# A change to a kernel

A Trainium2 kernel in raw Bass. Each change is traced through the code before it is run; then its result is given, and at the end why.

## The inputs

From the reference program:

~~~python
D_MODEL = 1024
BATCH = 1
SEQ = 128
DEPTH = 4
DEC_BATCH = 1
DEC_SEQ = 256
PAST_LEN = 128
GRID_W = 64
N_MIXERS = 4
Q_BLOCK = 128
RMS_EPS = 1e-6
ROPE_THETA = 10000.0
NEG_INF = -1e30
D_FF = 2816
FFN_RES = 0.5
N_MOD = 9
HEAD_DIM = 64
A_HEADS = 16
A_KV_HEADS = 4
A_WINDOW = 128
B_HEADS = 16
B_KV_HEADS = 4
C_HEADS = 16
C_Q_RANK = 384
C_KV_RANK = 256
C_NOPE = 64
C_ROPE = 32
C_V = 64
C_QK = C_NOPE + C_ROPE
D_HEADS = 16
NA_ROWS = 8
NA_COLS = 16
NA_QCOLS = 16
NA_KCOLS = 2 * NA_COLS
N_A = (DEPTH + 3) // 4
N_B = (DEPTH + 2) // 4
N_C = (DEPTH + 1) // 4
N_D = DEPTH // 4
kernel_name = 'hybrid_diffusion_interleaved_step'
~~~

The reference program's inputs, by name, type and shape:

~~~text
x_prompt: float32 [1, 128, 1024]
x_sample: float32 [1, 256, 1024]
cache_a_k: float32 [1, 1, 128, 4, 64]
cache_a_v: float32 [1, 1, 128, 4, 64]
cache_b_k: float32 [1, 1, 128, 4, 64]
cache_b_v: float32 [1, 1, 128, 4, 64]
cache_c_kv: float32 [1, 1, 128, 256]
cache_c_krope: float32 [1, 1, 128, 32]
cache_d_k: float32 [1, 1, 128, 16, 64]
cache_d_v: float32 [1, 1, 128, 16, 64]
c: float32 [1, 1024]
c_ctx: float32 [1024]
mod_w: float32 [4, 1024, 9216]
mod_b: float32 [4, 9216]
norm_ff1: float32 [4, 1024]
norm_mix: float32 [4, 1024]
norm_ff2: float32 [4, 1024]
ff1_w_gu: float32 [4, 1024, 5632]
ff1_w_down: float32 [4, 2816, 1024]
ff2_w_gu: float32 [4, 1024, 5632]
ff2_w_down: float32 [4, 2816, 1024]
a_w_qkv: float32 [1, 1024, 1536]
a_q_norm: float32 [1, 64]
a_k_norm: float32 [1, 64]
a_sink: float32 [1, 16]
a_w_o: float32 [1, 1024, 1024]
b_w_qkv: float32 [1, 1024, 1536]
b_q_norm: float32 [1, 64]
b_k_norm: float32 [1, 64]
b_w_o: float32 [1, 1024, 1024]
c_w_down: float32 [1, 1024, 672]
c_q_lnorm: float32 [1, 384]
c_kv_lnorm: float32 [1, 256]
c_w_uq: float32 [1, 384, 1536]
c_w_ukv: float32 [1, 256, 2048]
c_q_norm: float32 [1, 96]
c_k_norm: float32 [1, 96]
c_w_o: float32 [1, 1024, 1024]
d_w_qkv: float32 [1, 1024, 3072]
d_q_norm: float32 [1, 64]
d_k_norm: float32 [1, 64]
d_rpb: float32 [1, 16, 15, 31]
d_w_o: float32 [1, 1024, 1024]
~~~

## The kernel

This version passes the check below. Parts that the changes do not touch are left out, as marked.

~~~python
from contextlib import ExitStack
import numpy as np
import concourse.bass as bass
from concourse import mybir
ALU = mybir.AluOpType
ACT = mybir.ActivationFunctionType
AX = mybir.AxisListType
F32 = mybir.dt.float32
F32R = mybir.dt.float32r
P = 128
D = 1024
KD = D // P
N_CTX = 128
N_LAT = 256
N_TOK = N_CTX + N_LAT
TT = N_TOK // P
N_PAST = 128
D_FF = 2816
KF = D_FF // P
DEPTH = 4
N_STAGE = 3 * DEPTH
HD = 64
# ... lines 23 to 27 left out
C_Q_RANK, C_KV_RANK, C_ROPE, C_NOPE = 384, 256, 32, 64
KQ, KC = C_Q_RANK // P, C_KV_RANK // P
C_QK = C_NOPE + C_ROPE
C_DOWN = C_Q_RANK + C_KV_RANK + C_ROPE
NA_ROWS, NA_COLS = 8, 16
RPB_R, RPB_C = 2 * NA_ROWS - 1, 2 * NA_COLS - 1
RPB_PAD = GRID_W - NA_COLS
RPB_W = RPB_C + 2 * RPB_PAD
RMS_EPS = 1e-6
ROPE_THETA = 10000.0
NEG = -1e30
FFN_RES = 0.5
GU_STEPS = KF
GU_CHUNK = KD * 2 * P
DN_STEPS = KD
DN_CHUNK = KF * P
WO_STEPS = KD // 2
WO_CHUNK = KD * 2 * P
QKV_W = 384
QKV_CHUNK = KD * QKV_W
QKT_BANKS = (2, 4, 0, 1)
C_BANKS = ((0, 1, 2), (3, 6, 7))
CT_BANKS = (0, 1, 2, 3, 5)
C_DOWN_COLS = (C_Q_RANK, C_KV_RANK + C_ROPE)
C_UQ_W, C_UKV_W = 2 * C_QK, 2 * 2 * HD
# ... lines 53 to 64 stand in the diff
B_PT = (6, 7)
GROUPS = {"A": 4, "B": 4, "C": 8, "D": 8}
HPG = {"A": 4, "B": 4, "C": 2, "D": 2}
KVPG = {"A": 1, "B": 1, "C": 2, "D": 2}
def stage_kind(s):
    return "ABCD"[(s // 3) % 4] if s % 3 == 1 else "F"
def chunk_base():
# ... lines 72 to 74 left out
    for s in range(N_STAGE):
        assert base[-1] % 2 == 0
# ... lines 77 to 86 stand in the diff
    return B_O[pair if HPG[kind] > 2 else g % 2]
def proj_bank(g, t):
# ... lines 89 to 91 left out
class Count:
    def __init__(self, sem, start=0):
        self.sem, self.n, self.at = sem, start, {}
    def mark(self, key, times=1):
        self.at[key] = self.n
        self.n += times
    def after(self, key, i=0):
        return self.at[key] + i + 1
class Chain:
    def __init__(self, eng, s):
        self.eng, self.sem, self.base, self.per, self.i, self.local = eng, s, 0, 0, None, 0
# ... lines 103 to 105 left out
    def link(self, ins):
        ins.then_inc(self.sem, 1)
        self.local += 1
        self.eng.wait_ge(self.sem, self.value())
# ... lines 110 to 120 left out
def build(nc, a, out):
    with ExitStack() as ctx:
        def sb(name, shape, dt=F32):
            return ctx.enter_context(nc.sbuf_tensor(name, shape, dt))[:]
        def sem(name):
            return ctx.enter_context(nc.semaphore(name))
        ps = ctx.enter_context(nc.psum_tensor("ps", [P, 8, 512], F32))[:]
        x = sb("x", [P, KD, N_TOK])
# ... lines 129 to 146 stand in the diff
        ssq = sb("ssq", [P, N_TOK])
        sq = [sb(f"sq{i}", [P, N_TOK]) for i in range(2)]
        rstd = sb("rstd", [P, 4])
        msq = sb("msq", [P, 4])
        diag = sb("diag", [P, TT, P])
        tmp = [sb(f"tmp{i}", [P, N_TOK]) for i in range(2)]
        cond_in = sem("cond_in")
        x_in = sem("x_in")
# ... lines 155 to 170 stand in the diff
        ssq_ready = Count(sem("ssq_ready"), 1)
        silu_ready = Count(sem("silu_ready"))
# ... lines 173 to 210 left out
        kv_out = sem("kv_out")
        pe_step, act_step, dve_step, pool_step = (sem(n) for n in ("pe_step", "act_step", "dve_step", "pool_step"))
        first_unit, kv_sent, n_kv = {}, {}, 0
# ... lines 214 to 259 left out
        tiles = {}
        for kind in "FABCD":
            with ExitStack() as own:
                def part(name, shape, dt=F32):
# ... lines 264 to 275 stand in the diff
                v["p"] = [part(f"p{i}", [P, 512]) for i in range(3)]
                v["pt"] = [part(f"pt{i}", [P, 512]) for i in range(2)]
# ... lines 278 to 303 left out
                else:
# ... lines 305 to 324 left out
                    if kind == "D":
                        v["bias"] = [part(f"bias{i}", [P, 2, 6, GRID_W]) for i in range(2)]
# ... lines 327 to 334 stand in the diff
            "C": ["g", "gd", "cos", "sin", "cache", "kr"],
            "D": ["g", "mask", "ck", "cv"],
# ... lines 337 to 341 left out
        w_dram = {"gu": a["ffn_gu"], "dn": a["ffn_dn"]}
# ... lines 343 to 351 left out
        def width(s, c):
            if c == CB[s + 1] - CB[s]:
                return width(s + 1, 0) if s + 1 < N_STAGE else 0
            if stage_kind(s) == "F":
                return GU_CHUNK if c < GU_STEPS else DN_CHUNK
# ... lines 357 to 422 stand in the diff
                        load_w(CB[s] + c - c % 2, c % 2, n, src)
            sp.wait_ge(x_updated.sem, x_updated.after(N_STAGE - 1, KD - 1))
            sp.dma_start(out["y"], x[:]).then_inc(out_done, 16)
            sp.wait_ge(out_done, 16)
        @block.gpsimd
        def _(pool):
# ... lines 429 to 431 left out
            chain = Chain(pool, pool_step)
            chain.base = 2
            def power(dst, src, ready, key, done):
                pool.wait_ge(ready.sem, ready.after(key))
                n = src.shape[1]
                pool.tensor_tensor(dst, src, neghalf[:, 0:n], ALU.pow).then_inc(done.sem, 1)
            def scale_heads(s, g):
# ... lines 439 to 441 left out
                if kind != "C":
# ... lines 443 to 445 left out
                    pool.tensor_tensor(v["nrm"].rearrange("p t (h d) -> p t h d", h=nh), raw,
                                       r.to_broadcast([P, TT, nh, HD]), ALU.mult).then_inc(head_scaled.sem, 1)
                    return
                regions = ((slice(0, TT), slice(0, 2), 6, 0), (slice(0, 4), slice(2, 4), 8, 6))
                for i, (t, h, n, at) in enumerate(regions):
                    r = v["hrs"][:, at:at + n].rearrange("p (t h) -> p t h", h=2).unsqueeze(3)
                    z = v["cat"][g % 2][:, t, h, :]
                    chain.link(pool.tensor_tensor(z, z, r.to_broadcast([P, n // 2, 2, C_QK]), ALU.mult))
                    gain = v["g"][:, i, :].unsqueeze(1).unsqueeze(1).to_broadcast([P, n // 2, 2, C_QK])
                    ins = pool.tensor_tensor(z, z, gain, ALU.mult)
# ... lines 456 to 482 stand in the diff
                def load_bias(g):
                    if g >= 2:
                        pool.wait_ge(qkt_made.sem, qkt_made.after((s, g - 1)))
                    for rl in range(2):
                        for h in range(2):
                            src = a["d_rpb"]
                            at = ((2 * g + h) * RPB_R + 5 - rl) * RPB_W
# ... lines 490 to 496 left out
                def rotary_key(g):
                    for h in (2, 3):
                        ins = pool.tensor_copy(v["cat"][g % 2][:, :, h, C_NOPE:C_QK], v["kr"][:])
                    ins.then_inc(kr_ready.sem, 1)
                if kind == "C":
# ... lines 502 to 507 left out
                    for name, src in (("new_c_kv", v["cdn"][:, 0, C_Q_RANK:C_Q_RANK + C_KV_RANK]),
                                      ("new_c_krope", v["cdn"][:, 0, C_Q_RANK + C_KV_RANK:C_DOWN])):
                        pool.dma_start(out[name], src).then_inc(kv_out, 16)
                for g in range(GROUPS[kind]):
# ... lines 512 to 519 left out
                    if kind != "C":
                        kw = KVPG[kind] * HD
                        pool.wait_ge(qn_ready.sem, qn_ready.after((s, g)))
                        pool.dma_start(out[f"new_{kind.lower()}_k"][:, g * kw:(g + 1) * kw],
                                       v["qn"][:, 0, HPG[kind] * HD:HPG[kind] * HD + kw]).then_inc(kv_out, 16)
                        pool.dma_start(out[f"new_{kind.lower()}_v"][:, g * kw:(g + 1) * kw],
                                       v["raw"][g % 3][:, 0, QKV_W - kw:QKV_W]).then_inc(kv_out, 16)
            pool.wait_ge(kv_out, kv_sent[N_STAGE - 1])
        @block.tensor
# ... lines 529 to 543 stand in the diff
                    mm = pe.matmul(ps[:, B_NORM, t:t + 1], ssq[:, t * P:(t + 1) * P], ones[:, 0:1],
                                   start=True, stop=True)
                mm.then_inc(stats_made.sem, 1)
# ... lines 547 to 549 left out
            def gu_first(s):
                pe.wait_ge(w_split_lo.sem, w_split_lo.after(s, 0))
                w = [q[0][:, 0:GU_CHUNK].rearrange("p (k u c) -> p k u c", k=KD, u=2) for q in (w_hi, w_lo)]
                for k in range(KD):
                    pe.wait_ge(h_ready.sem, h_ready.after(s, k))
                    for u in range(2):
                        for i, (lh, rh) in enumerate(((w[0], h_hi), (w[0], h_lo), (w[1], h_hi))):
                            mm = pe.matmul(ps[:, u, 0:N_TOK], lh[:, k, u, :], rh[:, k, :],
                                           start=(k == 0 and i == 0), stop=(k == KD - 1 and i == 2))
                mm.then_inc(w_used.sem, 1)
            def gu_step(s, j, par):
                pe.wait_ge(w_split_hi.sem, w_split_hi.after(s, j))
                pe.wait_ge(prod_ready.sem, prod_ready.at[s] + j - 1)
                w = [q[par][:, 0:GU_CHUNK].rearrange("p (k u c) -> p k u c", k=KD, u=2) for q in (w_hi, w_lo)]
                for u in range(2):
                    for k in range(KD):
                        for h in (h_hi, h_lo):
                            pe.matmul(ps[:, 2 * par + u, 0:N_TOK], w[0][:, k, u, :], h[:, k, :],
                                      start=(k == 0 and h is h_hi), stop=False)
                pe.wait_ge(w_split_lo.sem, w_split_lo.after(s, j))
                for u in range(2):
                    for k in range(KD):
                        mm = pe.matmul(ps[:, 2 * par + u, 0:N_TOK], w[1][:, k, u, :], h_hi[:, k, :],
                                       start=False, stop=(k == KD - 1))
                mm.then_inc(w_used.sem, 1)
            def dn_step(s, m, par, first=False):
                c = GU_STEPS + m
                pe.wait_ge(w_split_hi.sem, w_split_hi.after(s, c))
                pe.wait_ge(x_updated.sem, x_updated.at[s] + m - 1)
                if first:
                    pe.wait_ge(prod_ready.sem, prod_ready.after(s, GU_STEPS - 2))
                    pe.wait_ge(act_ready.sem, act_ready.after(s, KF - 3))
                for k in range(KF):
                    if first and k >= KF - 2:
                        pe.wait_ge(act_ready.sem, act_ready.after(s, k))
                    for y in (act_hi, act_lo):
                        pe.matmul(ps[:, par, 0:N_TOK], w_hi[par][:, k * P:(k + 1) * P],
                                  y[:, k * N_TOK:(k + 1) * N_TOK], start=(k == 0 and y is act_hi), stop=False)
                pe.wait_ge(w_split_lo.sem, w_split_lo.after(s, c))
                for k in range(KF):
                    mm = pe.matmul(ps[:, par, 0:N_TOK], w_lo[par][:, k * P:(k + 1) * P],
                                   act_hi[:, k * N_TOK:(k + 1) * N_TOK], start=False, stop=(k == KF - 1))
                mm.then_inc(w_used.sem, 1)
# ... lines 593 to 732 left out
            def compress(s):
                v = tiles["C"]
                for c in range(2):
# ... lines 736 to 738 left out
                    if c == 0:
# ... lines 740 to 746 left out
                        mm.then_inc(w_used.sem, 1)
                        continue
                    for t in range(TT):
                        mm = split_product(
# ... lines 751 to 753 left out
                    mm.then_inc(w_used.sem, 1)
                pe.wait_ge(c_norm_ready.sem, c_norm_ready.after("cq"))
                for n in range(KQ + KC):
                    for t in range(TT):
                        mm = pe.transpose(ps[:, CT_BANKS[n], t * P:(t + 1) * P],
                                          v["cdn"][:, t, n * P:(n + 1) * P], ident[:])
# ... lines 760 to 783 stand in the diff
                    dn_step(s, 0, 0, True)
                    dn_step(s, 1, 1)
                    with pe.Fori(1, DN_STEPS // 2) as pair:
# ... lines 787 to 819 left out
                for c in range(WO_STEPS):
# ... lines 821 to 824 left out
                    for b in range(2):
                        pe.wait_ge(x_updated.sem, x_updated.at[s] + 2 * c + b - 1)
                        at = lambda k: slice(k * 2 * P + b * P, k * 2 * P + (b + 1) * P)
                        mm = split_product(b, (0, N_TOK),
                                           lambda i, k: (w_hi, w_lo)[i][par][:, at(k)],
                                           lambda i, k: (v["oT_hi"], v["oT_lo"])[i][:, k, :], KD)
                        mm.then_inc(wo_half.sem if b == 0 else w_used.sem, 1)
        @block.scalar
        def _(act):
            chain = Chain(act, act_step)
            def split_hi(n, par, w):
                act.wait_ge(w_landed[par], landed(n))
                act.wait_ge(w_used.sem, n + par + 1)
                act.activation(w_hi[par][:, 0:w], w_raw[par][:, 0:w], ACT.Copy).then_inc(w_split_hi.sem, 1)
            def modulated_hi(s, k):
                act.wait_ge(xr_ready.sem, xr_ready.after(s, k))
                shift = mod[:, 3 * KD * (s % 3) + k, :]
# ... lines 842 to 876 stand in the diff
                square(s, m, par)
            def raw(s, g, t):
# ... lines 879 to 885 left out
                if t == 0 and g >= 3 and kind != "C":
                    act.wait_ge(kv_out, kv_sent[s, g - 2])
                bank = ps[:, proj_bank(g, t), :]
                if kind != "C":
                    act.activation(v["raw"][g % 3][:, t, :], bank[:, 0:QKV_W], ACT.Copy).then_inc(raw_ready.sem, 1)
# ... lines 891 to 949 left out
            def compress(s):
                v = tiles["C"]
                for c in range(2):
# ... lines 953 to 957 left out
                    for t in range(TT):
                        w = (C_Q_RANK, C_KV_RANK)[c]
                        chain.link(act.activation(v["junk"][:, 0:w], v["cdn"][:, t, at:at + w], ACT.Square,
                                                  accum_out=v["cms"][:, c, t:t + 1]))
                act.sem_inc(c_raw_ready, 1)
                for n in range(KQ + KC):
                    act.wait_ge(c_t_made, n + 1)
                    dst = v["cqT_hi"][:, n, :] if n < KQ else v["ckT_hi"][:, n - KQ, 0:N_TOK]
                    act.activation(dst, ps[:, CT_BANKS[n], 0:N_TOK], ACT.Copy).then_inc(c_hi_ready, 1)
                act.wait_ge(mixer_in, n_loads["C"])
                act.activation(v["ckT_hi"][:, :, N_TOK:N_TOK + N_PAST], v["cache"][:], ACT.Copy).then_inc(c_hi_ready, 1)
            def squares():
                for m in range(KD):
                    if m >= 2:
# ... lines 972 to 984 stand in the diff
            uu = 0
            for s in range(N_STAGE):
                for k in range(KD):
                    modulated_hi(s, k)
                kind = stage_kind(s)
# ... lines 990 to 1008 stand in the diff
                        for par in range(2):
                            dn_step(s, i + par, par, DN_CHUNK)
# ... lines 1011 to 1056 left out
        def _(dve):
            chain = Chain(dve, dve_step)
            for c in (w_split_lo, prod_ready, act_ready, x_updated):
                dve.sem_inc(c.sem, 2)
            dve.sem_inc(ssq_ready.sem, 1)
            def split_lo(n, par, w):
# ... lines 1063 to 1101 stand in the diff
                                  ALU.add).then_inc(ms_ready.sem, 1)
                dve.wait_ge(rstd_ready.sem, rstd_ready.after(s))
# ... lines 1104 to 1109 stand in the diff
                    dve.wait_ge(h_hi_ready.sem, h_hi_ready.after(s, k))
                    for c, (i, j) in enumerate(((0, P), (P, N_TOK))):
                        ins = dve.scalar_tensor_tensor(out=h_lo[:, k, i:j], in0=tmp[k % 2][:, i:j],
                                                       scalar=m[:, k, c:c + 1], in1=h_hi[:, k, i:j],
                                                       op0=ALU.add, op1=ALU.subtract)
                    ins.then_inc(h_ready.sem, 1)
                for k in range(KD):
# ... lines 1117 to 1119 left out
                    for c, (i, j) in enumerate(((0, P), (P, N_TOK))):
                        ins = dve.scalar_tensor_tensor(out=tmp[k % 2][:, i:j], in0=x[:, k, i:j],
                                                       scalar=m[:, KD + k, c:c + 1], in1=ps[:, B_NORM, i:j],
                                                       op0=ALU.mult, op1=ALU.mult)
                    ins.then_inc(xr_ready.sem, 1)
                low(KD - 2)
                low(KD - 1)
            def add_squares(s, m, par):
                dve.wait_ge(sq_ready.sem, sq_ready.after(s, m))
                dve.wait_ge(ssq_ready.sem, ssq_ready.at[s] + m)
                dve.tensor_tensor(ssq[:], ssq[:], sq[par][:], ALU.add).then_inc(ssq_ready.sem, 1)
            def residual(s, m, bank, done, val):
                dve.wait_ge(done, val)
                g = mod[:, 3 * KD * (s % 3):3 * KD * (s % 3 + 1), :]
                for c, (i, j) in enumerate(((0, P), (P, N_TOK))):
                    if isinstance(m, int):
                        xs, gate = x[:, m, i:j], g[:, 2 * KD + m, c:c + 1]
                    else:
                        xs = x[:, bass.ds(m, 1), i:j].rearrange("p o t -> p (o t)")
                        gate = g[:, bass.ds(2 * KD + m, 1), c:c + 1].rearrange("p o c -> p (o c)")
# ... lines 1140 to 1164 stand in the diff
                dve.wait_ge(rbc_made.sem, rbc_made.after(s))
                chain.link(dve.memset(ssq[:], 0.0))
# ... lines 1167 to 1253 left out
                v = tiles["D"]
                dve.wait_ge(bias_in[g % 2], 64 * (g // 2 + 1))
                b = v["bias"][g % 2].rearrange("p h d c -> p (h d) c")
                chain.link(dve.scalar_tensor_tensor(out=b, in0=b, scalar=1 / scale_of["D"],
                                                    in1=v["mask"][:].unsqueeze(1).to_broadcast([P, 12, GRID_W]),
                                                    op0=ALU.mult, op1=ALU.add))
# ... lines 1260 to 1315 left out
            def compress(s):
# ... lines 1317 to 1324 left out
                ins.then_inc(c_norm_ready.sem, 1)
# ... lines 1326 to 1328 left out
                for c, (i, j) in enumerate(((0, C_Q_RANK), (C_Q_RANK, C_Q_RANK + C_KV_RANK))):
                    for t in range(TT):
                        ins = dve.scalar_tensor_tensor(out=v["cdn"][:, t, i:j], in0=v["cdn"][:, t, i:j],
                                                       scalar=v["crs"][:, c, t:t + 1], in1=v["gd"][:, i:j],
                                                       op0=ALU.mult, op1=ALU.mult)
                ins.then_inc(c_norm_ready.sem, 1)
                for n in range(KQ + KC):
# ... lines 1336 to 1338 left out
                    dve.tensor_tensor(lo, ps[:, CT_BANKS[n], 0:N_TOK], hi, ALU.subtract).then_inc(c_t_ready, 1)
                dve.wait_ge(c_hi_ready, KQ + KC + 1)
# ... lines 1341 to 1363 stand in the diff
                norm(s)
# ... lines 1365 to 1399 stand in the diff
                    if width(s, c):
                        split_lo(CB[s] + c - c % 2, c % 2, width(s, c))
# ... lines 1402 to 1408 left out
                for g in range(n_g):
# ... lines 1410 to 1413 left out
                    for u in range(n_u + 3):
# ... lines 1415 to 1422 left out
                            inverse(s, g, u - 1, uu + u - 1)
                        if u == 2 and more:
                            split_chunk(nd + g + 3)
# ... lines 1426 to 1431 stand in the diff
                        m = 2 * c + b
                        if b == 0:
# ... lines 1434 to 1437 left out
def kernel(**inputs):
    import concourse.bacc as bacc
    from concourse.bass_utils import run_bass_kernel_spmd
    def arr(name):
        return np.asarray(inputs[name])
    def rows(w, *shape):
        return w.reshape(w.shape[0] // P, P, *shape)
    def by_channel(w):
        return w.reshape(w.shape[0], -1, P).transpose(2, 0, 1)
# ... lines 1447 to 1454 stand in the diff
    gu = np.stack([arr("ff1_w_gu"), arr("ff2_w_gu")], axis=1)
    a["ffn_gu"] = gu.reshape(2 * DEPTH, KD, P, 2, KF, P).transpose(0, 4, 2, 1, 3, 5).reshape(-1, P, GU_CHUNK)
    dn = np.stack([arr("ff1_w_down"), arr("ff2_w_down")], axis=1)
# ... lines 1458 to 1465 left out
        return np.concatenate(parts, axis=3).transpose(2, 1, 0, 3).reshape(groups, P, QKV_CHUNK)
# ... lines 1467 to 1489 left out
    dn = arr("c_w_down")[0].reshape(KD, P, C_DOWN).transpose(1, 0, 2)
# ... lines 1491 to 1518 left out
    arrays, ins = {}, {}
# ... lines 1520 to 1522 left out
        ins[name] = nc.dram_tensor(f"in_{name}", v.shape, F32, kind="ExternalInput").ap()
# ... lines 1524 to 1534 left out
~~~

## The check

Each version is built for the chip and then run in the instruction-level simulator with its race detector on. The run must end, and the outputs must be finite and agree with the reference within bounds. A version can fail by a data race, a semaphore race, a deadlock, NaN or inf, wrong values, a read of memory that it has not written, or a refusal by the build. The simulator fills memory that was never written with NaN and refuses most reads of bytes that still belong to an earlier tile.

## Change 1, to the kernel above

~~~diff
--- before.py
+++ after.py
@@ -53,12 +53,13 @@
 C_UP_CHUNK = KQ * C_UQ_W + KC * C_UKV_W
 SLOT = QKV_CHUNK
 N_PART = 9
-SLABS = ((0, 1), (2, 3, 4), (5, 6, 7), ())
-SLAB_SLOTS = 4
-BOOT_BATCH, BOOT_SLOTS = 2, 8
+SLAB_SLOTS = 3
+BOOT_PARTS = 2
+BOOT_BATCH = 2
+BOOT_DMAS = BOOT_PARTS * KD // BOOT_BATCH
 BOOT_FLIGHT = 3
 B_NORM = 3
-B_PART = 4
+B_JUNK = (4, 6)
 B_S = (0, 1)
 B_P = (2, 4)
 B_O = (3, 5)
@@ -77,10 +78,29 @@
         base.append(base[-1] + per[stage_kind(s)])
     return base
 CB = chunk_base()
-def first_part(s):
-    return N_PART * (s // 3) + (3 if s % 3 == 0 else 8)
-def n_parts(s):
-    return 5 if s % 3 == 0 else 4 if s + 1 < N_STAGE else 1
+def slab_plan():
+    plan, n = {}, BOOT_PARTS * KD
+    for s in range(N_STAGE):
+        if s % 3 == 1:
+            continue
+        end = KD * (N_PART * (s // 3) + 8) if s % 3 == 0 else min(KD * N_PART * (s // 3 + 1) + 3 * KD,
+                                                                  KD * N_PART * DEPTH)
+        left = end - n
+        steps = []
+        for c in range(GU_STEPS + DN_STEPS):
+            if c < GU_STEPS - 2:
+                k = 1
+            elif c < GU_STEPS:
+                k = 2
+            else:
+                k = -(-left // (GU_STEPS + DN_STEPS - c))
+            k = min(k, left)
+            steps.append(range(n, n + k))
+            n, left = n + k, left - k
+        assert n == end
+        plan[s] = steps
+    return plan
+SLABS = slab_plan()
 def proj_tiles(kind):
     return 4 if kind == "C" else TT
 def out_bank(kind, g, pair):
@@ -129,18 +149,12 @@
         h_hi = sb("h_hi", [P, KD, N_TOK], F32R)
         h_lo = sb("h_lo", [P, KD, N_TOK], F32R)
         w_raw = [sb(f"w_raw{i}", [P, SLOT]) for i in range(2)]
-        w_hi, scaled = [], []
-        for i in range(2):
-            with ExitStack() as tail:
-                tail.enter_context(nc.sbuf_tensor(f"w_hi{i}_chunk", [P, GU_CHUNK], F32R))
-                scaled.append(tail.enter_context(nc.sbuf_tensor(f"scaled{i}", [P, D], F32))[:])
-            w_hi.append(sb(f"w_hi{i}", [P, SLOT], F32R))
+        w_hi = [sb(f"w_hi{i}", [P, SLOT], F32R) for i in range(2)]
         w_lo = [sb(f"w_lo{i}", [P, SLOT], F32R) for i in range(2)]
-        slab = [sb(f"slab{i}", [P, D]) for i in range(2)] + [w[:, GU_CHUNK:GU_CHUNK + D] for w in w_raw]
         ident = sb("ident", [P, P])
         ones = sb("ones", [P, P])
         neghalf = sb("neghalf", [P, 16])
-        cond = sb("cond", [P, KD, 2])
+        cond = sb("cond", [P, 2, D])
         mod_b = sb("mod_b", [P, DEPTH * N_PART * KD])
         gains = sb("gains", [P, N_STAGE, KD])
         mod = sb("mod", [P, N_PART * KD, 2])
@@ -155,16 +169,14 @@
         consts_in = sem("consts_in")
         w_landed = [sem("w_landed0"), sem("w_landed1")]
         slab_landed = [sem(f"slab_landed{i}") for i in range(SLAB_SLOTS)]
-        boot_landed = [sem(f"boot_landed{i}") for i in range(BOOT_SLOTS)]
+        boot_landed = [sem(f"boot_landed{i}") for i in range(BOOT_DMAS)]
         mixer_in = sem("mixer_in")
         w_split_hi = Count(sem("w_split_hi"))
         w_split_lo = Count(sem("w_split_lo"), 2)
         w_used = Count(sem("w_used"), 2)
-        slab_scaled = sem("slab_scaled")
-        slab_added = sem("slab_added")
-        slab_summed = sem("slab_summed")
-        part_turned = sem("part_turned")
-        part_read = sem("part_read")
+        cond_ready = sem("cond_ready")
+        mod_in = sem("mod_in")
+        slab_used = sem("slab_used")
         act_ready = Count(sem("act_ready"), 2)
         x_updated = Count(sem("x_updated"), 2)
         sq_ready = Count(sem("sq_ready"))
@@ -264,12 +276,12 @@
                     return own.enter_context(nc.sbuf_tensor(f"{kind}_{name}", shape, dt))[:]
                 v = tiles[kind] = {}
                 if kind == "F":
-                    v["acc"] = part("acc", [P, 2, D])
                     with ExitStack() as at_first:
                         v["boot"] = [at_first.enter_context(nc.sbuf_tensor(f"boot{i}", [P, BOOT_BATCH, D], F32))[:]
-                                     for i in range(BOOT_SLOTS)]
+                                     for i in range(BOOT_DMAS - 1)]
                     v["act_hi"] = part("act_hi", [P, KF * N_TOK], F32R)
                     v["act_lo"] = part("act_lo", [P, KF * N_TOK], F32R)
+                    v["slab"] = [part(f"slab{i}", [P, D]) for i in range(SLAB_SLOTS)]
                     continue
                 w = C_UQ_W + C_UKV_W if kind == "C" else QKV_W
                 nh = HPG[kind] + KVPG[kind]
@@ -327,8 +339,8 @@
                         v["mask"] = part("mask", [P, GRID_W])
         act_hi, act_lo = tiles["F"]["act_hi"], tiles["F"]["act_lo"]
         sil, prod = sq, tmp
-        acc, boot = tiles["F"]["acc"], tiles["F"]["boot"]
-        acc_of_scale = w_raw[1][:, 0:2 * D].rearrange("p (c d) -> p c d", c=2)
+        slab = tiles["F"]["slab"]
+        boot = tiles["F"]["boot"] + [w_raw[1][:, 0:BOOT_BATCH * D].rearrange("p (t d) -> p t d", t=BOOT_BATCH)]
         mixer_loads = {
             "A": ["g", "cos", "sin", "mask", "sink", "ck", "cv"],
             "B": ["g", "cos", "sin", "ck", "cv"],
@@ -357,66 +369,51 @@
             return chunk_src(s, c)[1]
         def landed(n):
             return 8 * n + 16
-        def scaled_to(part, k):
-            return KD * (part - 1) + k + 1
-        def added_to(part, k):
-            return (KD - 1) * (part - 1) + k
-        def summed_to(part, k):
-            return KD * part + k + 1
+        def used(n, c=1):
+            return 2 * n + c + 1
         block = ctx.enter_context(nc.Block())
         @block.sync
         def _(sp):
             def load_w(n, par, dst_w, src):
                 sp.wait_ge(w_split_lo.sem, n + par + 1)
                 sp.dma_start(w_raw[par][:, 0:dst_w], src).then_inc(w_landed[par], 16)
-            def load_gu(s, j, par):
-                f = 2 * (s // 3) + (s % 3 == 2)
-                load_w(CB[s] + j - par, par, GU_CHUNK,
-                       w_dram["gu"][bass.ds(f * GU_STEPS + j, 1)].rearrange("o p c -> (o p) c"))
-            def load_slab(part, k):
-                sp.wait_ge(slab_summed, summed_to(part, k) - SLAB_SLOTS)
-                sp.dma_start(slab[k % SLAB_SLOTS][:], a["mod_w"][bass.ds(KD * part + k, 1)].rearrange(
-                    "o p c -> (o p) c")).then_inc(slab_landed[k % SLAB_SLOTS], 16)
-            def load_part(s, i):
-                for q in range(4):
-                    load_gu(s, 4 * i + q + 2, q % 2)
-                    for k in SLABS[q]:
-                        load_slab(first_part(s) + i, k)
+            def load_slab(n):
+                i = n - BOOT_PARTS * KD
+                if i >= SLAB_SLOTS:
+                    sp.wait_ge(slab_used, used(n - SLAB_SLOTS))
+                sp.dma_start(slab[i % SLAB_SLOTS][:], a["mod_w"][n]).then_inc(slab_landed[i % SLAB_SLOTS], 16)
+            def load_boot(i):
+                if i >= BOOT_FLIGHT:
+                    sp.wait_ge(boot_landed[i - BOOT_FLIGHT], 16)
+                sp.dma_start(boot[i][:], a["mod_w"][i * BOOT_BATCH:(i + 1) * BOOT_BATCH].rearrange(
+                    "t p c -> p t c")).then_inc(boot_landed[i], 16)
             sp.dma_start(cond[:], a["cond"]).then_inc(cond_in, 16)
-            for i in range(3 * KD // BOOT_BATCH):
-                if i >= BOOT_FLIGHT:
-                    n = i - BOOT_FLIGHT
-                    sp.wait_ge(boot_landed[n % BOOT_SLOTS], 16 * (n // BOOT_SLOTS + 1))
-                if i >= BOOT_SLOTS:
-                    sp.wait_ge(slab_summed, BOOT_BATCH * (i - BOOT_SLOTS + 1))
-                sp.dma_start(boot[i % BOOT_SLOTS][:], a["mod_w"][i * BOOT_BATCH:(i + 1) * BOOT_BATCH].rearrange(
-                    "t p c -> p t c")).then_inc(boot_landed[i % BOOT_SLOTS], 16)
-                if i == BOOT_SLOTS - 2:
-                    sp.dma_start(x[:], a["x"]).then_inc(x_in, 16)
-                    for dst, name in ((ident, "ident"), (mod_b, "mod_b"), (gains, "gains")):
-                        sp.dma_start(dst[:], a[name]).then_inc(consts_in, 16)
+            for dst, name in ((mod_b, "mod_b"), (gains, "gains")):
+                sp.dma_start(dst[:], a[name]).then_inc(mod_in, 16)
+            for i in range(BOOT_DMAS - 2):
+                load_boot(i)
+            sp.dma_start(x[:], a["x"]).then_inc(x_in, 16)
+            sp.dma_start(ident[:], a["ident"]).then_inc(consts_in, 16)
+            for i in range(BOOT_DMAS - 2, BOOT_DMAS):
+                load_boot(i)
             for s in range(N_STAGE):
                 f = 2 * (s // 3) + (s % 3 == 2)
                 if stage_kind(s) == "F":
-                    for par in range(2):
-                        if s == 0 and par == 1:
-                            sp.wait_ge(part_turned, 2)
-                        load_gu(s, par, par)
-                    load_part(s, 0)
-                    if n_parts(s) > 1:
-                        with sp.Fori(1, n_parts(s)) as i:
-                            load_part(s, i)
-                    if 2 * n_parts(s) + 1 < GU_STEPS // 2:
-                        with sp.Fori(2 * n_parts(s) + 1, GU_STEPS // 2) as pair:
-                            i = 2 * pair
-                            for par in range(2):
-                                load_gu(s, i + par, par)
-                    sp.wait_ge(slab_summed, summed_to(first_part(s) + n_parts(s) - 1, KD - 1))
-                    with sp.Fori(0, DN_STEPS // 2) as pair:
-                        i = 2 * pair
-                        for par in range(2):
-                            load_w(CB[s] + GU_STEPS + i, par, DN_CHUNK,
-                                   w_dram["dn"][bass.ds(f * DN_STEPS + i + par, 1)].rearrange("o p c -> (o p) c"))
+                    for c in range(GU_STEPS + DN_STEPS):
+                        if s == 0 and c == 1:
+                            sp.wait_ge(slab_used, used(BOOT_PARTS * KD - 1))
+                        if c < GU_STEPS:
+                            load_w(CB[s] + c - c % 2, c % 2, GU_CHUNK, w_dram["gu"][f * GU_STEPS + c])
+                        else:
+                            load_w(CB[s] + c - c % 2, c % 2, DN_CHUNK, w_dram["dn"][f * DN_STEPS + c - GU_STEPS])
+                        if c == 1 and s % 3 == 2:
+                            sp.wait_ge(x_updated.sem, x_updated.after(s - 1, KD - 1))
+                            sp.wait_ge(kv_out, kv_sent[s])
+                        if c:
+                            for n in SLABS[s][c - 1]:
+                                load_slab(n)
+                    for n in SLABS[s][-1]:
+                        load_slab(n)
                 else:
                     for c in range(CB[s + 1] - CB[s]):
                         src, n = chunk_src(s, c)
@@ -456,27 +453,14 @@
                     if i == 0:
                         chain.link(ins)
                 ins.then_inc(head_scaled.sem, 1)
-            def add_slab(part, k, sums):
-                pool.wait_ge(slab_scaled, scaled_to(part, k))
-                if k > 1:
-                    pool.wait_ge(slab_added, added_to(part, k - 1))
-                pool.tensor_tensor(sums[:, 0, :], sums[:, 0, :], scaled[k % 2][:], ALU.add).then_inc(slab_added, 1)
-            for part, sums in ((1, acc_of_scale), (2, acc)):
-                for k in range(1, KD):
-                    add_slab(part, k, sums)
             for s in range(N_STAGE):
                 kind = stage_kind(s)
                 power(rstd[:, 0:TT], msq[:, 0:TT], ms_ready, s, rstd_ready)
                 if kind == "F":
-                    for k in range(1, KD):
-                        add_slab(first_part(s), k, acc)
-                    if n_parts(s) > 1:
-                        with pool.Fori(1, n_parts(s)) as i:
-                            for k in range(1, KD):
-                                add_slab(first_part(s) + i, k, acc)
                     continue
                 v = tiles[kind]
                 pool.wait_ge(w_used.sem, w_used.at[s])
+                pool.wait_ge(slab_used, used(SLABS[s - 1][-1][-1]))
                 for name in mixer_loads[kind]:
                     dst = v[name][:, 3, :] if name == "kr" else v[name][:]
                     pool.dma_start(dst, a[f"{kind.lower()}_{name}"]).then_inc(mixer_in, 16)
@@ -529,15 +513,6 @@
         def _(pe):
             chain = Chain(pe, pe_step)
             pe.sem_inc(w_used.sem, 2)
-            def turn_part(part, sums):
-                pe.wait_ge(slab_summed, summed_to(part, KD - 1))
-                if not isinstance(part, int) or part > 0:
-                    pe.wait_ge(slab_added, added_to(part, KD - 1))
-                    pe.wait_ge(part_read, part)
-                for i in range(2 * KD):
-                    mm = pe.transpose(ps[:, B_PART + i // 4, i % 4 * P:(i % 4 + 1) * P],
-                                      sums.rearrange("p c d -> p (c d)")[:, i * P:(i + 1) * P], ident[:])
-                mm.then_inc(part_turned, 1)
             def norm(s):
                 pe.wait_ge(ssq_ready.sem, ssq_ready.after(s - 1, KD - 1))
                 for t in range(TT):
@@ -760,24 +735,15 @@
                     mm.then_inc(c_t_made, 1)
                 pe.wait_ge(c_t_ready, KQ + KC + 1)
             pe.wait_ge(pool_step, 2)
-            pe.wait_ge(consts_in, 16 * 3)
-            for part in range(3):
-                turn_part(part, acc_of_scale if part == 1 else acc)
+            pe.wait_ge(consts_in, 16)
             uu = 0
             for s in range(N_STAGE):
                 norm(s)
                 kind = stage_kind(s)
                 if kind == "F":
                     gu_first(s)
-                    for j in range(1, 4):
-                        gu_step(s, j, j % 2)
-                    turn_part(first_part(s), acc)
-                    if n_parts(s) > 1:
-                        with pe.Fori(1, n_parts(s)) as i:
-                            for q in range(4):
-                                gu_step(s, 4 * i + q, q % 2)
-                            turn_part(first_part(s) + i, acc)
-                    with pe.Fori(2 * n_parts(s), GU_STEPS // 2) as pair:
+                    gu_step(s, 1, 1)
+                    with pe.Fori(1, GU_STEPS // 2) as pair:
                         i = 2 * pair
                         for par in range(2):
                             gu_step(s, i + par, par)
@@ -842,35 +808,18 @@
                 act.activation(h_hi[:, k, 0:P], tmp[k % 2][:, 0:P], ACT.Identity, bias=shift[:, 0:1])
                 act.activation(h_hi[:, k, P:N_TOK], tmp[k % 2][:, P:N_TOK], ACT.Identity,
                                bias=shift[:, 1:2]).then_inc(h_hi_ready.sem, 1)
-            def scale_slab(part, k, w, sums):
-                if k == 0 and isinstance(part, int) and part < 3:
-                    if part == 2:
-                        act.wait_ge(part_turned, 1)
-                        act.wait_ge(slab_added, added_to(1, KD - 1))
-                elif k == 0:
-                    act.wait_ge(part_turned, part)
-                elif k > 2:
-                    act.wait_ge(slab_added, added_to(part, k - 2))
-                act.activation(sums[:, 0, :] if k == 0 else scaled[k % 2][:], w, ACT.Copy,
-                               scale=cond[:, k, 0:1]).then_inc(slab_scaled, 1)
             def square(s, m, par):
                 act.wait_ge(x_updated.sem, x_updated.after(s, m))
                 act.activation(sq[par][:], x[:, m, :] if isinstance(m, int) else
                                x[:, bass.ds(m, 1), :].rearrange("p o t -> p (o t)"),
                                ACT.Square).then_inc(sq_ready.sem, 1)
-            def gu_step(s, j, par, w_next, part=None, slabs=()):
-                def scale_next(ks):
-                    for k in ks:
-                        act.wait_ge(slab_landed[k % SLAB_SLOTS], 32 * (part - 3) + 16 * (k // SLAB_SLOTS + 1))
-                        scale_slab(part, k, slab[k % SLAB_SLOTS], acc)
+            def gu_step(s, j, par, w_next):
                 split_hi(CB[s] + j + 1 - (1 - par), 1 - par, w_next)
-                scale_next(slabs[0:2])
                 act.wait_ge(w_used.sem, w_used.after(s, j))
                 act.activation(sil[par][:], ps[:, 2 * par, 0:N_TOK], ACT.Silu).then_inc(silu_ready.sem, 1)
                 act.wait_ge(prod_ready.sem, prod_ready.after(s, j))
                 act.activation(act_hi[:, bass.ds(j * N_TOK, N_TOK)], prod[par][:],
                                ACT.Copy).then_inc(act_hi_ready.sem, 1)
-                scale_next(slabs[2:])
             def dn_step(s, m, par, w_next):
                 if w_next:
                     split_hi(CB[s] + GU_STEPS + m + 1 - (1 - par), 1 - par, w_next)
@@ -972,13 +921,8 @@
                         act.wait_ge(ssq_ready.sem, ssq_ready.after(-1, m - 2))
                     act.activation(sq[m % 2][:], x[:, m, :], ACT.Square).then_inc(sq_ready.sem, 1)
             act.wait_ge(cond_in, 16)
-            chain.link(act.activation(cond[:], cond[:], ACT.Silu))
-            for part, sums in ((1, acc_of_scale), (2, acc)):
-                for k in range(KD):
-                    n = part * KD + k
-                    batch = n // BOOT_BATCH
-                    act.wait_ge(boot_landed[batch % BOOT_SLOTS], 16 * (batch // BOOT_SLOTS + 1))
-                    scale_slab(part, k, boot[batch % BOOT_SLOTS][:, n % BOOT_BATCH, :], sums)
+            for c in range(2):
+                act.activation(cond[:, c, :], cond[:, c, :], ACT.Silu).then_inc(cond_ready, 1)
             act.wait_ge(x_in, 16)
             squares()
             split_hi(0, 0, GU_CHUNK)
@@ -990,19 +934,11 @@
                 if kind == "F":
                     if kv_sent[s]:
                         act.wait_ge(kv_out, kv_sent[s])
-                    for q in range(4):
-                        gu_step(s, q, q % 2, GU_CHUNK, first_part(s), SLABS[q])
-                    if n_parts(s) > 1:
-                        with act.Fori(1, n_parts(s)) as i:
-                            for q in range(4):
-                                gu_step(s, 4 * i + q, q % 2, GU_CHUNK, first_part(s) + i, SLABS[q])
-                    if 2 * n_parts(s) < (GU_STEPS - 2) // 2:
-                        with act.Fori(2 * n_parts(s), (GU_STEPS - 2) // 2) as pair:
-                            i = 2 * pair
-                            for par in range(2):
-                                gu_step(s, i + par, par, GU_CHUNK)
+                    with act.Fori(0, (GU_STEPS - 2) // 2) as pair:
+                        i = 2 * pair
+                        for par in range(2):
+                            gu_step(s, i + par, par, GU_CHUNK)
                     gu_step(s, GU_STEPS - 2, 0, GU_CHUNK)
-                    act.wait_ge(slab_added, added_to(first_part(s) + n_parts(s) - 1, KD - 1))
                     gu_step(s, GU_STEPS - 1, 1, DN_CHUNK)
                     with act.Fori(0, (DN_STEPS - 2) // 2) as pair:
                         i = 2 * pair
@@ -1063,39 +999,32 @@
                 dve.wait_ge(w_split_hi.sem, n + par + 1)
                 dve.tensor_tensor(w_lo[par][:, 0:w], w_raw[par][:, 0:w], w_hi[par][:, 0:w],
                                   ALU.subtract).then_inc(w_split_lo.sem, 1)
-            def modulation(part, n):
-                m = mod[:, part % N_PART * KD:(part % N_PART + n) * KD, :]
-                chain.link(dve.tensor_tensor(m, m, mod_b[:, part * KD:(part + n) * KD].unsqueeze(2).to_broadcast(
-                    [P, n * KD, 2]), ALU.add))
-                for i in range(n):
-                    q = (part + i) // 3
-                    z = m[:, i * KD:(i + 1) * KD, :]
-                    if (part + i) % 3 == 1:
-                        chain.link(dve.scalar_tensor_tensor(out=z, in0=z, scalar=1.0,
-                                                            in1=gains[:, q, :].unsqueeze(2).to_broadcast([P, KD, 2]),
-                                                            op0=ALU.add, op1=ALU.mult))
-                    if (part + i) % 3 == 2 and stage_kind(q) == "F":
-                        chain.link(dve.tensor_scalar(z, z, FFN_RES, None, ALU.mult))
-            def sum_slab(part, k, w, sums, kinds=(1,)):
-                if k > 0:
-                    dve.wait_ge(slab_summed, summed_to(part, k - 1))
-                elif isinstance(part, int) and part < 3:
-                    if part == 2:
-                        dve.wait_ge(part_turned, 1)
-                else:
-                    dve.wait_ge(part_turned, part)
-                for c in kinds:
-                    if k == 0:
-                        ins = dve.tensor_scalar(sums[:, c, :], w, cond[:, k, c:c + 1], None, ALU.mult)
-                    else:
-                        ins = dve.scalar_tensor_tensor(out=sums[:, c, :], in0=w, scalar=cond[:, k, c:c + 1],
-                                                       in1=sums[:, c, :], op0=ALU.mult, op1=ALU.add)
-                ins.then_inc(slab_summed, 1)
-            def sum_partitions(part, at):
-                dve.wait_ge(part_turned, part + 1)
-                dve.tensor_reduce(mod[:, bass.ds(at * KD, KD), :].rearrange("p m c -> p c m"),
-                                  ps[:, B_PART:B_PART + 4, :].rearrange("p b (m r) -> p (b m) r", r=P).rearrange(
-                                      "p (c m) r -> p c m r", c=2), AX.X, ALU.add).then_inc(part_read, 1)
+            def bias_and_scale():
+                dve.wait_ge(mod_in, 32)
+                b = mod_b.rearrange("p (q t m) -> p q t m", t=3, m=KD)
+                chain.link(dve.scalar_tensor_tensor(out=b[:, :, 1, :], in0=b[:, :, 1, :], scalar=1.0, in1=gains[:],
+                                                    op0=ALU.add, op1=ALU.mult))
+                b3 = mod_b.rearrange("p (l q t m) -> p l q t m", q=3, t=3, m=KD)
+                for q in (0, 2):
+                    chain.link(dve.tensor_scalar(b3[:, :, q, 2, :], b3[:, :, q, 2, :], FFN_RES, None, ALU.mult))
+            def use_slab(n, w):
+                part, m = n // KD, n % KD
+                q = part // 3
+                scale = (1.0, gains[:, q, m:m + 1], FFN_RES if q % 3 != 1 else 1.0)[part % 3]
+                for c in range(2):
+                    junk = ps[:, B_JUNK[c]:B_JUNK[c] + 2, :].rearrange("p b c -> p (b c)")
+                    if n:
+                        dve.wait_ge(slab_used, used(n - 1, c))
+                    dve.tensor_tensor_reduce(out=junk, in0=w, in1=cond[:, c, :], scale=scale,
+                                                   scalar=mod_b[:, n:n + 1], op0=ALU.mult, op1=ALU.add,
+                                                   accum_out=mod[:, n % (N_PART * KD), c:c + 1]).then_inc(slab_used, 1)
+            def use_slabs(s, c):
+                for n in SLABS[s][c]:
+                    i = n - BOOT_PARTS * KD
+                    dve.wait_ge(slab_landed[i % SLAB_SLOTS], 16 * (i // SLAB_SLOTS + 1))
+                    use_slab(n, slab[i % SLAB_SLOTS][:])
+            def mod_ready(s, t):
+                dve.wait_ge(slab_used, used(KD * (3 * s + t + 1) - 1))
             def norm(s):
                 dve.wait_ge(stats_made.sem, stats_made.after(s))
                 dve.tensor_scalar(msq[:, 0:TT], ps[:, B_NORM, 0:TT], 1.0 / D, RMS_EPS, ALU.mult,
@@ -1104,6 +1033,7 @@
                 dve.tensor_tensor(diag[:], ident[:].unsqueeze(1).to_broadcast([P, TT, P]),
                                   rstd[:, 0:TT].unsqueeze(2).to_broadcast([P, TT, P]),
                                   ALU.mult).then_inc(diag_ready.sem, 1)
+                mod_ready(s, 1)
                 dve.wait_ge(rbc_made.sem, rbc_made.after(s))
                 m = mod[:, 3 * KD * (s % 3):3 * KD * (s % 3 + 1), :]
                 def low(k):
@@ -1140,25 +1070,23 @@
                     ins = dve.scalar_tensor_tensor(out=xs, in0=ps[:, bank, i:j], scalar=gate, in1=xs,
                                                    op0=ALU.mult, op1=ALU.add)
                 ins.then_inc(x_updated.sem, 1)
-            def gu_step(s, j, par, w_next, part=None, slabs=()):
-                def sum_next(ks):
-                    for k in ks:
-                        dve.wait_ge(slab_scaled, scaled_to(part, k))
-                        sum_slab(part, k, slab[k % SLAB_SLOTS], acc)
+            def gu_step(s, j, par, w_next):
                 split_lo(CB[s] + j + 1 - (1 - par), 1 - par, w_next)
-                sum_next(slabs[0:2])
+                use_slabs(s, j)
                 dve.wait_ge(silu_ready.sem, silu_ready.after(s, j))
                 dve.wait_ge(act_ready.sem, act_ready.at[s] + j - 1)
                 dve.tensor_tensor(prod[par][:], ps[:, 2 * par + 1, 0:N_TOK], sil[par][:],
                                   ALU.mult).then_inc(prod_ready.sem, 1)
                 dve.wait_ge(act_hi_ready.sem, act_hi_ready.after(s, j))
-                cols = bass.ds(j * N_TOK, N_TOK)
+                cols = slice(j * N_TOK, (j + 1) * N_TOK)
                 dve.tensor_tensor(act_lo[:, cols], prod[par][:], act_hi[:, cols],
                                   ALU.subtract).then_inc(act_ready.sem, 1)
-                sum_next(slabs[2:])
             def dn_step(s, m, par, w_next):
                 if w_next:
                     split_lo(CB[s] + GU_STEPS + m + 1 - (1 - par), 1 - par, w_next)
+                use_slabs(s, GU_STEPS + m)
+                if m == 0:
+                    mod_ready(s, 2)
                 residual(s, m, par, w_used.sem, w_used.after(s, GU_STEPS + m))
                 add_squares(s, m, par)
             def clear_squares(s):
@@ -1341,23 +1269,14 @@
                 dve.tensor_tensor(v["ckT_lo"][:, :, N_TOK:N_TOK + N_PAST], v["cache"][:],
                                   v["ckT_hi"][:, :, N_TOK:N_TOK + N_PAST], ALU.subtract).then_inc(c_t_ready, 1)
             chain.link(dve.memset(ssq[:], 0.0))
-            dve.wait_ge(act_step, 1)
-            for part in range(3):
-                for k in range(KD):
-                    n = part * KD + k
-                    batch = n // BOOT_BATCH
-                    dve.wait_ge(boot_landed[batch % BOOT_SLOTS], 16 * (batch // BOOT_SLOTS + 1))
-                    sum_slab(part, k, boot[batch % BOOT_SLOTS][:, n % BOOT_BATCH, :],
-                             acc_of_scale if part == 1 else acc, (0, 1) if part == 0 else (1,))
-                if part == 1:
-                    sum_partitions(0, 0)
-            dve.wait_ge(consts_in, 16 * 3)
+            bias_and_scale()
+            dve.wait_ge(cond_ready, 2)
+            for n in range(BOOT_PARTS * KD):
+                dve.wait_ge(boot_landed[n // BOOT_BATCH], 16)
+                use_slab(n, boot[n // BOOT_BATCH][:, n % BOOT_BATCH, :])
+            dve.wait_ge(consts_in, 16)
             for m in range(KD):
                 add_squares(-1, m, m % 2)
-            sum_partitions(1, 1)
-            sum_partitions(2, 2)
-            dve.wait_ge(part_read, 3)
-            modulation(0, 3)
             split_lo(0, 0, GU_CHUNK)
             uu = 0
             for s in range(N_STAGE):
@@ -1365,35 +1284,10 @@
                 clear_squares(s)
                 kind = stage_kind(s)
                 if kind == "F":
-                    part, n, at = first_part(s), n_parts(s), first_part(s) % N_PART
-                    for q in range(4):
-                        gu_step(s, q, q % 2, GU_CHUNK, part, SLABS[q])
-                    sum_partitions(part, at)
-                    if n > 1:
-                        with dve.Fori(1, n) as i:
-                            for q in range(4):
-                                gu_step(s, 4 * i + q, q % 2, GU_CHUNK, part + i, SLABS[q])
-                            sum_partitions(part + i, i + 3 if at == 3 else i - 1)
-                    if 2 * n < (GU_STEPS - 2) // 2:
-                        with dve.Fori(2 * n, (GU_STEPS - 2) // 2) as pair:
-                            i = 2 * pair
-                            for par in range(2):
-                                gu_step(s, i + par, par, GU_CHUNK)
-                    gu_step(s, GU_STEPS - 2, 0, GU_CHUNK)
-                    gu_step(s, GU_STEPS - 1, 1, DN_CHUNK)
-                    dve.wait_ge(part_read, part + n)
-                    if at == 3:
-                        modulation(part, n)
-                    else:
-                        modulation(part, 1)
-                        if n > 1:
-                            modulation(part + 1, n - 1)
-                    with dve.Fori(0, (DN_STEPS - 2) // 2) as pair:
-                        i = 2 * pair
-                        for par in range(2):
-                            dn_step(s, i + par, par, DN_CHUNK)
-                    dn_step(s, DN_STEPS - 2, 0, DN_CHUNK)
-                    dn_step(s, DN_STEPS - 1, 1, width(s, GU_STEPS + DN_STEPS))
+                    for j in range(GU_STEPS):
+                        gu_step(s, j, j % 2, GU_CHUNK if j < GU_STEPS - 1 else DN_CHUNK)
+                    for m in range(DN_STEPS):
+                        dn_step(s, m, m % 2, DN_CHUNK if m < DN_STEPS - 1 else width(s, GU_STEPS + DN_STEPS))
                     continue
                 n_g, n_u, nd = GROUPS[kind], len(units(kind)), n_down[kind]
                 def split_chunk(c):
@@ -1426,6 +1320,7 @@
                         next(ahead, None)
                     uu += n_u
                 o_lo(s, n_g - 1)
+                mod_ready(s, 2)
                 for c in range(WO_STEPS):
                     split_chunk(nd + n_g + c + 1)
                     for b in range(2):
@@ -1447,8 +1342,8 @@
     a = {}
     x = np.concatenate([arr("x_prompt")[0], arr("x_sample")[0]], axis=0)
     a["x"] = x.T.reshape(KD, P, N_TOK).transpose(1, 0, 2)
-    a["cond"] = np.stack([arr("c_ctx"), arr("c")[0]], axis=-1).reshape(KD, P, 2).transpose(1, 0, 2)
-    a["mod_w"] = arr("mod_w").reshape(DEPTH, KD, P, N_PART, D).transpose(0, 3, 1, 2, 4).reshape(-1, P, D)
+    a["cond"] = np.broadcast_to(np.stack([arr("c_ctx"), arr("c")[0]]), (P, 2, D))
+    a["mod_w"] = arr("mod_w").transpose(0, 2, 1).reshape(-1, P, D)
     a["mod_b"] = arr("mod_b").reshape(-1, P).T
     a["gains"] = by_channel(np.stack([arr("norm_ff1"), arr("norm_mix"), arr("norm_ff2")], axis=1).reshape(N_STAGE, D))
     a["ident"] = np.eye(P, dtype=np.float32)
~~~

### Trace

1. Hunks in order.
- Constants: `SLAB_SLOTS = 3`, `BOOT_PARTS = 2`, `BOOT_DMAS = 8`, `B_JUNK = (4, 6)`.
- `slab_plan` replaces `first_part`/`n_parts`.
- `cond` grows to [P, 2, D]; the `scaled` overlays and common slabs go.
- Semaphores `cond_ready`, `mod_in`, `slab_used` replace five.
- F tiles lose `acc` and gain three `slab`; boot 7 lies in `w_raw[1]`.
- SP loads weights and slabs in static loops.
- Pool drops `add_slab` and gains a `slab_used` wait.
- PE drops `turn_part`; its loops merge.
- ACT drops `scale_slab`.
- DVE gets `bias_and_scale`, `use_slab`, `mod_ready`, and static F loops.
- The host broadcasts `cond` and transposes `mod_w`.

2. Host layout. `transpose(0, 2, 1).reshape(-1, P, D)` makes row n hold output channels 128n..128n+127 on partitions and the inputs on the free axis. There are 4·72 = 288 rows. The dot product with `cond[:, c, :]` gives channel n·128+p, stored at `mod[:, n % 72, c]`. With n = 8·part+m this is the column that the readers take: shift k, scale KD+k, gate 2KD+m within 24·(s%3). Column 0 of c is still `c_ctx`.

3. Arithmetic. Scale parts need (sum+b+1)·g. `bias_and_scale` sets b to (b+1)·g over [P,12,8], matching `gains`, and `use_slab` multiplies by `gains[:, q, m:m+1]`. Gate parts of q%3 in {0,2} have the bias halved through `b3` and the product by `FFN_RES`. Mixer gates use 1.0. These agree with the removed `modulation`, if the reduction starts from `scalar`, as the named arguments indicate; the Trainium skill does not describe this call.

4. Plan counts. s=0: n=16, end 64, left 48; c=0..19 take 20, c=20,21 take 4, then 24 over 8 steps is 3 each. s=2: 64 to 96, 24 then 1 each. s=3: 96 to 136, 24 then 2 each. s=9: ends at 8·35 = 280. s=11: 8 slabs in c=0..7, then empty ranges, ending at 288. Could `SLABS[s - 1][-1][-1]` index an empty range? Only s-1 = 0,3,6,9 are used, with 3 or 2 slabs in the last step.

5. Are values ready when read? `mod_ready(0, 1)` wants n=15, the last boot. `mod_ready(0, 2)` wants 23, used at c=7, before m=0. Stage 1 wants 39 and 47, both below 64. Stage 2 wants 63, and then 71, used at its c=7. Stage 3 wants 87 and 95, both below 96. No wait is ahead of its producer on DVE's queue. Does a column get overwritten too early? Stage 2 writes parts 9..11 over stage 0's columns, and stage 3 writes parts 15,16 over stage 2's shift and scale. ACT's reads of those shifts precede `h_hi_ready`, on which DVE waited before.

6. DVE same-engine ordering. `used(n, c)` = 2n+c+1. For n=1, c=0 the wait is 1, covering the previous write of junk pair 4,5; for c=1 it is 2. The middle case n=40, c=1 waits 80, with 81 increments already issued, so it can be met. The gates and scales, read as pointer scalars, have the explicit `mod_ready`; the `mod_b` writes are linked by `chain.link`; `cond` has `cond_ready` 2; `gains` has `mod_in` 32, the full count of both DMAs.

7. PSUM. junk is 1024 fp32, banks 4-5 and 6-7. During F stages PE writes `2 * par + u`, banks 0..3, and `par` 0,1 in the down step; norm uses 3. ACT reads 0 and 2. Could junk of dn step 7 meet the mixer's PE writes in 4..7? Mixer products need `h_ready` of that stage, which comes from DVE after those writes on its FIFO, and `mod_ready` there waits on slab counts. On the other side, F after a mixer begins junk only after `norm(s)`. The writes are 4-byte, so VectorE may write them, and both tensor inputs are in SBUF at partition 0.

8. Boot. Seven buffers of 8192 bytes take 57344, inside act_hi+act_lo at 2·33792 = 67584, so the slab tiles behind them are disjoint. Boot 7 fills `w_raw[1][:, 0:2048]`. The load of chunk 1 is gated by `slab_used` ≥ `used(15)` = 32. ACT's act_hi writes over boots follow `prod_ready` from DVE, after all boot uses. Chunk 0 loads after all boots are issued, and DVE waits on no weight before the boots end.

9. Slab ring. Slab i waits `used(n - 3)` = 2(n-3)+2, so one DMA at a time is counted on each `slab_landed`, and 16·(i//3+1) is exact. Deadlock? DVE step j first needs chunk j+1, then slabs j; SP issues load_w(j+1), then slabs j. With three slabs in a step the waits name slabs of earlier steps. At the end, DVE's step 29 splits the next stage's chunk 0; SP first loads `SLABS[s][-1]`, which waits only on slabs of earlier steps, then that chunk. It moves.

10. Slabs share memory with mixer tiles. From F to mixer, pool's loads wait for the last slab use; ACT's mixer writes follow stage-s modulation, which follows DVE. From mixer to F, at c=1 SP waits `x_updated.after(s - 1, KD - 1)` and `kv_out` before the first slab. Could that wait block the mixer? Its last split needs only chunk 0 of stage s, loaded at c=0. At s=3,6,9 the predecessor is F.

11. Removed waits. PE keeps `consts_in` 16 for ident, now its only DMA, and DVE waits on it too. `part_turned` guarded `w_raw[1]`; step 8 replaces it. ACT's `slab_added` waits guarded the `scaled` tails, which are gone. PE runs j=0, 1, then pairs 1..10; ACT runs pairs 0..9, then 20, 21; DVE runs 0..21. All cover 22.

12. Space in bytes. Three x/h tensors 36864, six weight slots 73728, ident and ones 1024, neghalf 64, cond 8192, mod_b 1152, gains 384, mod 576, ssq 1536, sq 3072, rstd and msq 32, diag 1536, tmp 3072: 131232. F tiles are 67584+12288 = 79872. The total is 211104 against about 208 KiB, leaving about 1,700. Lines 173-210 and 214-259 are left out, so a further tensor there cannot be excluded. The common part itself shrinks by 64 bytes, so mixer kinds do not get worse.

13. Weighing. No ordering fault, deadlock or wrong index was found. The riskiest new access is the slab DMA into bytes shared with mixer tiles, closed by `sp.wait_ge(kv_out, kv_sent[s])` with the `x_updated` wait. The residual risk is a build refusal, over the narrow space or over `tensor_tensor_reduce` with pointer `scale` and `scalar` and a PSUM output. The forecast is a pass.

Verdict before the run: it passes the check (chance of passing: 80 in 100).

### Result

The version passed the check. It also gave the right result on a Trainium2 chip.

## Why change 1 passed

A near version failed with a data race:

~~~text
RaceCondition: Single-core race (core 0)
WRITE(ps) without proper synchronization with prior op WRITE(ps) which is DVE instruction #5, but this WRITE is only synchronized with DVE instructions through #4.
Prior Instruction I-13931 : DVE TENSOR_TENSOR_REDUCE wait:S[boot_landed0]>=16 out=[dt.float32@ps_set+3072:[[4096, 128], [1, 1024]], dt.float32@mod_set:[[144, 128], [1, 1]]] in=[dt.float32@boot0_set:[[2048, 128], [1, 1024]], dt.float32@cond_set:[[2048, 128], [1, 1024]], dt.float32@mod_b_set:[[288, 128], [1, 1]], 1] isa_opcode=174 verify=True op_name=TENSOR_TENSOR_REDUCE rd1_en=True subdim=0 shape=CustomDveShape.TTSS imm2=0.0 row=1 perf_max=0 stateful=False 
[cut]
~~~

From that version to this one (the hunks that bear on the fault; 4 others are left out):

~~~diff
--- before.py
+++ after.py
@@ -60,5 +60,5 @@
 BOOT_FLIGHT = 3
 B_NORM = 3
-B_JUNK = 6
+B_JUNK = (4, 6)
 B_S = (0, 1)
 B_P = (2, 4)
@@ -370,4 +370,6 @@
         def landed(n):
             return 8 * n + 16
+        def used(n, c=1):
+            return 2 * n + c + 1
         block = ctx.enter_context(nc.Block())
         @block.sync
@@ -1010,10 +1012,11 @@
                 q = part // 3
                 scale = (1.0, gains[:, q, m:m + 1], FFN_RES if q % 3 != 1 else 1.0)[part % 3]
-                junk = ps[:, B_JUNK:B_JUNK + 2, :].rearrange("p b c -> p (b c)")
                 for c in range(2):
-                    ins = dve.tensor_tensor_reduce(out=junk, in0=w, in1=cond[:, c, :], scale=scale,
+                    junk = ps[:, B_JUNK[c]:B_JUNK[c] + 2, :].rearrange("p b c -> p (b c)")
+                    if n:
+                        dve.wait_ge(slab_used, used(n - 1, c))
+                    dve.tensor_tensor_reduce(out=junk, in0=w, in1=cond[:, c, :], scale=scale,
                                                    scalar=mod_b[:, n:n + 1], op0=ALU.mult, op1=ALU.add,
-                                                   accum_out=mod[:, n % (N_PART * KD), c:c + 1])
-                ins.then_inc(slab_used, 1)
+                                                   accum_out=mod[:, n % (N_PART * KD), c:c + 1]).then_inc(slab_used, 1)
             def use_slabs(s, c):
                 for n in SLABS[s][c]:
~~~

The tightest place is the discarded product of `tensor_tensor_reduce`. Every call writes 1024 fp32 of `ps`, and calls follow each other on DVE. Here c = 0 writes banks 4-5 and c = 1 writes 6-7, through `B_JUNK[c]`. Before a pair is reused, `dve.wait_ge(slab_used, used(n - 1, c))` waits for the call two places back, and each call increments `slab_used`: n = 1, c = 0 waits for 1, c = 1 for 2.

The near version used `B_JUNK = 6` for both c, had no wait between them, and incremented only after c = 1. Its message names I-13931, a write at `ps_set+3072` (6·512, bank 6) from `boot0_set` with `mod_set` offset 0, so n = 0, c = 0. It is DVE #5, which fits the memset and the three linked operations of `bias_and_scale` ahead of it. The later write is cut, likely n = 0, c = 1.

The rule comes from the message: overlapping writes on one DVE queue need a wait or an explicit drain between them. The Trainium skill's VectorE page measures same-engine read-after-write as unsafe with no semaphore, but gives no measurement for write-after-write. The junk is never read, so harm from the near version on a chip is unshown (not run).

The trace in hindsight. The forecast was right. Step 6 decided it: waits 1, 2 and, at n = 40, c = 1, 80 against 81 issued increments all recount. Step 13 names the slab DMA as riskiest, though the near version broke on the junk writes that step 6 closes. In step 7 the closing order is thin: at stage 1 `mod_ready(s, 1)` waits only for 80, while stage 0's last slab brings 128, so that clause does not cover the last junk writes. The pass settles the space doubt, which rested on left-out lines, and the legality of `tensor_tensor_reduce` with pointer `scale` and `scalar` and a PSUM output. Its reduction start, guessed in step 3 from argument names, is settled by the right values.

To carry over. When a DVE instruction writes a throwaway full-size output beside its accumulator, treat the throwaway as a real write: check that each reuse of those PSUM banks waits on the completion of the instruction that last wrote them, on the same engine too.
